# A change to a kernel

A Trainium2 kernel in raw Bass. Each change is traced through the code before it is run; then its result is given, and at the end why.

## The inputs

From the reference program:

~~~python
D_MODEL = 1024
BATCH = 1
SEQ = 256
DEPTH = 2
D_MIX = 2 * D_MODEL
SSD_WIDTH = D_MIX // 2
SSD_HEAD_DIM = 64
SSD_HEADS = SSD_WIDTH // SSD_HEAD_DIM
SSD_GROUPS = 2
SSD_STATE = 64
SSD_CONV = 4
SSD_CHUNK = 128
D_XBC = SSD_WIDTH + 2 * SSD_GROUPS * SSD_STATE
D_SSD_IN = SSD_WIDTH + D_XBC + SSD_HEADS
MLSTM_WIDTH = D_MIX // 4
MLSTM_HEAD_DIM = 128
MLSTM_HEADS = MLSTM_WIDTH // MLSTM_HEAD_DIM
MLSTM_CONV = 4
MLSTM_CHUNK = 128
D_MLSTM_IN = 2 * MLSTM_WIDTH + 2 * MLSTM_HEADS
RWKV_WIDTH = D_MIX // 4
RWKV_HEAD_DIM = 64
RWKV_HEADS = RWKV_WIDTH // RWKV_HEAD_DIM
RWKV_DECAY_RANK = 64
RWKV_AAA_RANK = 64
RWKV_GATE_RANK = 128
D_RWKV_IN = 3 * RWKV_WIDTH + RWKV_DECAY_RANK + RWKV_AAA_RANK + RWKV_GATE_RANK
D_IN = D_SSD_IN + D_MLSTM_IN + D_RWKV_IN
D_FF = 2816
FFN_HALF = 0.5
EPS = 1e-6
RWKV_GN_EPS = 64e-5
_first_inputs = first_inputs
_narrow_inputs = first_inputs
DEPTH_2 = 1
ATTN_WIDTH = D_MODEL // 2
CONV_WIDTH = D_MODEL - ATTN_WIDTH
HEAD_DIM = 64
CONV_K = 3
def setup_inputs(seed=0):
    out = dict(first_inputs(seed))
    for name, value in second_inputs(seed + 1).items():
        if name != "x":
            out[name + "_2"] = value
    return out
def setup_inputs(seed=0):
    import zlib
    import numpy as np
    out = dict(_drawn_inputs(seed))
    spreads = {}
    factors = {}
    for name, (base, spread) in spreads.items():
        noise = np.random.default_rng([zlib.crc32(name.encode()), seed]).standard_normal(out[name].shape)
        drawn = base * np.exp(spread * noise) if base else spread * noise
        out[name] = jnp.asarray(drawn.astype(out[name].dtype))
    for name, factor in factors.items():
        out[name] = (out[name] * factor).astype(out[name].dtype)
    return out
~~~

## The kernel

This version passes the check below. Parts that the changes do not touch are left out, as marked.

~~~python
from contextlib import ExitStack
import numpy as np
import concourse.bass as bass
from concourse import mybir
F32 = mybir.dt.float32
I32 = mybir.dt.int32
F32R = mybir.dt.float32r
ALU = mybir.AluOpType
ACT = mybir.ActivationFunctionType
AX = mybir.AxisListType
T = 256
D = 1024
KT = D // 128
FF = 2816
NF = FF // 128
DEPTH = 2
SLOT = 2048
NSLOT = 3
AHEAD = 3
# ... lines 20 to 23 left out
LOGW = float(-np.exp(-0.5))
def columns(spec):
    at, out = 0, {}
# ... lines 27 to 30 left out
LAYER_SPEC = [
# ... lines 32 to 36 left out
LC, LN = columns(LAYER_SPEC)
SECOND_SPEC = [
# ... lines 39 to 41 left out
SC, SN = columns(SECOND_SPEC)
CONST_SPEC = [
    ("id", 128), ("ones", 128), ("bones", 128), ("cen", 128), ("b2", 2), ("m0", 128), ("gs", 128), ("gi", 256),
    ("lm", 7 * 128), ("al", 384),
]
CC, CN = columns(CONST_SPEC)
# ... lines 48 to 71 stand in the diff
            + [SSD_X + 128 * i for i in range(8)] + [ML0 + 512 + 128 * i for i in range(4)] + [128 * i for i in range(8)])
class Signal:
    known = False
    def __init__(self, sem):
        self.sem, self.n, self.at = sem, 0, {}
    def up(self, *event):
        self.n += 1
        if event:
            self.at[event] = self.n
        return self.sem, 1
    def on(self, *event):
        return self.sem, self.at[event] if Signal.known else 1
    def last(self):
        return self.sem, self.n
    def clear(self):
        self.n, self.at = 0, {}
class Blank:
    def wait_ge(self, sem, n):
        return self
    def then_inc(self, sem, n):
        return self
    def matmul(self, *a, **k):
        return self
    def transpose(self, *a, **k):
        return self
    def activation(self, *a, **k):
        return self
    def tensor_tensor(self, *a, **k):
        return self
    def tensor_scalar(self, *a, **k):
        return self
    def scalar_tensor_tensor(self, *a, **k):
        return self
# ... lines 105 to 112 left out
    def memset(self, *a, **k):
        return self
# ... lines 115 to 118 left out
        self.do, self.passed = engine, {}
    def wait_ge(self, sem, n):
        if n > self.passed.get(id(sem), 0):
            self.passed[id(sem)] = n
            self.do.wait_ge(sem, n)
# ... lines 124 to 126 left out
        before = len(out)
# ... lines 128 to 185 left out
def hybrid_kernel(nc, xin, wst, lp, sp2, cst, out):
    ctx = ExitStack()
    with ctx:
        def sb(name, shape, dt=F32):
            return ctx.enter_context(nc.sbuf_tensor(name, shape, dt))
        def sem(name):
            return ctx.enter_context(nc.semaphore(name))
# ... lines 193 to 196 left out
        in_pe, in_act, in_dve, in_pool = sig("in_pe"), sig("in_act"), sig("in_dve"), sig("in_pool")
        w_act, w_dve, w_pool = sig("w_act"), sig("w_dve"), sig("w_pool")
        f_pe, f_act, f_dve, f_pool = sig("f_pe"), sig("f_act"), sig("f_dve"), sig("f_pool")
        p_pe, p_act, p_dve, p_pool = sig("p_pe"), sig("p_act"), sig("p_dve"), sig("p_pool")
        s_pe, s_act, s_dve, s_pool = sig("s_pe"), sig("s_act"), sig("s_dve"), sig("s_pool")
        r_pe, r_act, r_dve, r_pool = sig("r_pe"), sig("r_act"), sig("r_dve"), sig("r_pool")
        l_pe, l_act, l_dve = ([sig(f"l_{n}{j}") for j in range(4)] for n in ("pe", "act", "dve"))
        d_pe, d_act, d_dve, d_pool = sig("d_pe"), sig("d_act"), sig("d_dve"), sig("d_pool")
        o_pe, o_act, o_dve, o_pool = sig("o_pe"), sig("o_act"), sig("o_dve"), sig("o_pool")
# ... lines 206 to 209 left out
        c_dve, m_act, m_dve = sig("c_dve"), sig("m_act"), sig("m_dve")
        s_c, s_c2, s_x, s_v, s_lp, s_sp, s_out = (sem(n) for n in ("s_c", "s_c2", "s_x", "s_v", "s_lp", "s_sp", "s_out"))
        s_slot = [sem(f"s_slot{i}") for i in range(NSLOT)]
        bank = [ctx.enter_context(nc.psum_tensor(f"bank{i}", [128, 512], F32)) for i in range(8)]
        ring = sb("ring", [128, NSLOT, SLOT])
        X = sb("X", [128, KT, T])
        XN = sb("XN", [128, KT, T])
        LP = sb("LP", [128, LN])
        SP2 = sb("SP2", [128, SN])
        C = sb("C", [128, CC["gs"]])
# ... lines 220 to 223 left out
        SM = sb("SM", [128, 192])
        SQ = sb("SQ", [128, 2, T])
        ACC = sb("ACC", [128, T])
        MOD = sb("MOD", [128, 72])
        KP = sb("KP", [128, 80])
        with ExitStack() as part_a:
            def sa(name, shape, dt=F32):
                return part_a.enter_context(nc.sbuf_tensor(name, shape, dt))
            LATE = sa("LATE", [128, 16 * T])
            RV = sa("RV", [128, 2 * 2304])
            ML = sa("ML", [128, 1411])
            XP = sa("XP", [128, 3, T + 3])
# ... lines 236 to 242 stand in the diff
            COL = sa("COL", [128, 512])
            XM = sa("XM", [128, 4, T + 3])
            UP = sa("UP", [128, 3, T + 1])
            XC = sa("XC", [128, 12, T])
            RW = sa("RW", [128, 8 * T])
            Y = sa("Y", [128, 16, T])
# ... lines 249 to 255 stand in the diff
        with ExitStack() as part_b:
            def sf(name, shape, dt=F32):
                return part_b.enter_context(nc.sbuf_tensor(name, shape, dt))
            WH = sf("WH", [128, AHEAD, SLOT], F32R)
            WL = sf("WL", [128, AHEAD, SLOT], F32R)
            XNH = sf("XNH", [128, KT, T + 2], F32R)
            XNL = sf("XNL", [128, KT, T + 2], F32R)
            with ExitStack() as part_c:
                HT = part_c.enter_context(nc.sbuf_tensor("HT", [128, 3, T], F32))
                GT = part_c.enter_context(nc.sbuf_tensor("GT", [128, 2, T], F32))
                FP = part_c.enter_context(nc.sbuf_tensor("FP", [128, 4, T + 2], F32))
# ... lines 267 to 272 stand in the diff
            RV2 = sf("RV2", [128, 3072])
            XP2 = sf("XP2", [128, 3, T + 2])
# ... lines 275 to 277 left out
        ones = C[:, CC["ones"]:CC["ones"] + 128]
# ... lines 279 to 282 left out
        def lpc(name, i=0, p=slice(0, 128)):
            return LP[p, LC[name] + i:LC[name] + i + 1]
# ... lines 285 to 290 stand in the diff
        place = {key: i for i, key in enumerate(plan)}
        splits = [i for i, (name, l, what) in enumerate(plan) if in_parts(name, what)]
        turn = {i: q for q, i in enumerate(splits)}
# ... lines 294 to 305 left out
        def turn_of(name, l, what):
            return turn[place[name, l, what]]
        def used(q):
            name, l, what = plan[splits[q]]
# ... lines 310 to 317 left out
        def pool_low(q):
            if q < AHEAD:
                return False
            name, l, what = plan[splits[q - AHEAD]]
# ... lines 322 to 333 left out
        def landed(i):
            return s_slot[i % NSLOT], 16 * (i // NSLOT + 1)
        def freed(i):
# ... lines 337 to 343 stand in the diff
            if not in_turn(q, free):
                return
            n, i = width(q), splits[q]
            if q >= AHEAD and not free:
                e.wait_ge(*used(q - AHEAD))
            e.wait_ge(*landed(i))
            e.do.activation(WH[:, slot[q], 0:n], ring[:, i % NSLOT, 0:n], ACT.Copy).then_inc(*w_act.up("high", q))
# ... lines 351 to 355 left out
        def dve_low(e, q, free=False):
            if in_turn(q, free) and not pool_low(q):
                low_part(e, w_dve, q)
# ... lines 359 to 366 left out
        def dve_rsqrt(e, signal, src, n, scale, bias, at, event, floor=False):
# ... lines 368 to 436 left out
        def pe_masks(e):
            e.wait_ge(s_c2, 16 * 10)
            e.wait_ge(*f_dve.on("add", 0, KT - 1))
            for half in range(2):
                p = slice(64 * half, 64 * half + 64)
                m = e.do.matmul(bank[7][p, 0:64], K64[p, 1, :], K64[p, 0, :], start=True, stop=True)
            m.then_inc(*in_pe.up("lt0"))
        def act_masks(e):
# ... lines 445 to 450 stand in the diff
        def sums_on(f):
            if f == 0:
                return in_pool.on("sum", KT - 2), in_act.on("sq", KT - 1)
            return o_pool.on("sum", f // 2, KT - 2) if f in (1, 3) else f_pool.on("sum", f - 1, KT - 2), (
# ... lines 455 to 461 left out
        def pe_ffn(e, f):
            gu, dn, l = ffn_names(f)
            for j in range(NF):
# ... lines 465 to 475 left out
                for h in range(2):
                    for k in range(KT):
                        if j + h == 0:
                            e.wait_ge(*x_low_on(f, k))
                            if f == 0:
                                e.wait_ge(*(w_dve.on("first half") if k < 4 else low_on(q)))
# ... lines 482 to 487 stand in the diff
                    e.wait_ge(s_c, 16)
                    if f == 2:
                        e.wait_ge(*f_dve.on("add", f - 1, 6))
                    pe_rstd_sums(e, f_pe, ("sums", f), bank[6], [(ACC[:, :], SQ[:, 1, :])])
                if f < 4 and j == root_at(f) + 1:
# ... lines 493 to 495 left out
                    pe_rows(e, f_pe, ("rows", f), bank[7], row)
            for n in range(KT):
                b = bank[n]
# ... lines 499 to 504 stand in the diff
                    for k in range(11):
                        kk = 11 * h + k
                        if n == 0:
# ... lines 508 to 513 stand in the diff
            e.wait_ge(*f_dve.on("h", f, j))
            e.do.activation(HH[:, j, :], HT[:, j % 3, :], ACT.Copy).then_inc(*f_act.up("hh", f, j))
        def act_ffn(e, f):
# ... lines 517 to 523 stand in the diff
                    e.do.activation(ACC[:, :], bank[7][:, 0:T], ACT.Copy).then_inc(*f_act.up("rstd", f))
                if f == 4:
# ... lines 526 to 608 left out
        def dve_ffn(e, f):
            gu, dn, l = ffn_names(f)
            if f == 4:
                e.wait_ge(*b_act.on("xnh2", 0))
                e.do.memset(FP[:, :, 0:2], 0.0).then_inc(*f_dve.up("pads"))
# ... lines 614 to 620 stand in the diff
                if f < 4 and j == root_at(f):
                    e.wait_ge(*f_pe.on("sums", f))
# ... lines 623 to 639 left out
            for n in range(KT):
                for h in range(2):
                    if h == 1:
# ... lines 643 to 649 left out
                        if f < 4:
                            e.wait_ge(*f_act.on("xnh", f, n))
                            e.do.scalar_tensor_tensor(XNL[:, n, 0:T], X[:, n, :], next_scale(f, n), XNH[:, n, 0:T].bitcast(F32),
# ... lines 653 to 658 stand in the diff
        def pool_ffn(e, f):
# ... lines 660 to 669 stand in the diff
                if f == 3:
                    e.wait_ge(*f_act.on("sq2", n))
                    if n == 0:
                        e.do.tensor_copy(FA[:, 2, :], FA[:, 0, :]).then_inc(*f_pool.up("sum2", n))
# ... lines 674 to 679 stand in the diff
        def landed_lp(l):
# ... lines 681 to 685 left out
        def fl(x):
            return x.rearrange("p n t -> p (n t)")
        def h2(x):
            return x.rearrange("p (h t) -> p h t", h=2)
        us, r_, k_, v_ = tiles(0, 14), tiles(0, 4), tiles(4, 4), tiles(8, 4)
        lw, cu, aa, kn = (late(4 * i) for i in range(4))
        p64 = slice(0, 64)
        rate, mst, scl, w0h, a0h, oka, mid, gf1, m2 = (KP[:, a:b] for a, b in (
            (0, 1), (1, 2), (2, 14), (14, 18), (18, 22), (22, 26), (26, 42), (42, 50), (50, 54)))
        def conved(ch):
# ... lines 696 to 703 stand in the diff
            return 28 <= i < 40
# ... lines 705 to 715 left out
        def pe_proj(e, l):
            f = 2 * l
            for i in range(43):
                n, s, b = i // 2, i % 2, tile_bank(i)
                for half in range(2):
                    if i < 40 and half == 0:
                        if i < 4:
                            e.wait_ge(*f_dve.on("add", f, 2 + i))
                        elif i < 14:
                            e.wait_ge(*p_dve.on("first", l, i - 4))
                        elif i < 16:
# ... lines 727 to 734 stand in the diff
                            e.wait_ge(*landed(place["w_in", l, ("two", n)]))
                            e.wait_ge(*p_dve.on("normed", l, 4))
                    if i < 40:
                        for kt in range(4 * half, 4 * half + 4):
# ... lines 739 to 743 left out
                            else:
                                wt = ring[:, place["w_in", l, ("two", n)] % NSLOT, :]
# ... lines 746 to 748 left out
                    if half and i == 0:
                        e.wait_ge(*f_pool.on("sum", f, KT - 2))
                        e.wait_ge(*f_act.on("sq", f, KT - 1))
                        e.wait_ge(*f_dve.on("add", f, 0))
                        pe_rstd_sums(e, p_pe, ("sums", l), bank[0], [(ACC[:, :], SQ[:, 1, :])])
                    if half and i == 2:
# ... lines 755 to 769 stand in the diff
                yield
                if split_at(i):
                    act_high(e, turn_of("w_in", l, ("two", i // 2)) + AHEAD)
# ... lines 773 to 785 stand in the diff
                        e.wait_ge(*p_dve.on("xpads", l))
                    if i >= 21:
                        e.wait_ge(*p_dve.on("second", l, i - 3))
                    wn, wb, bn, nt = taps(i)
                    e.do.activation(padded(i)[:, 3:T + 3], tile_bank(i)[:, 0:T], ACT.Copy).then_inc(*p_act.up())
                    e.do.activation(conved(channel(i)), tile_bank(i)[:, 0:T], ACT.Identity, scale=lpc(wn, 3 * nt + wb), bias=lpc(bn, wb)).then_inc(
                        *p_act.up("first", l, i))
                if is_gate(i):
                    e.do.activation(Y[:, gate(i), :], tile_bank(i)[:, 0:T], ACT.Copy, scale=0.5).then_inc(*p_act.up())
# ... lines 795 to 800 stand in the diff
            e.do.tensor_tensor(UP[:, i % 3, 1:T + 1], tile_bank(i)[:, 0:T], ACC[:, :], ALU.mult).then_inc(*p_dve.up("first", l, i))
# ... lines 802 to 809 stand in the diff
                wn, wb, bn, nt = taps(i)
                e.wait_ge(*p_act.on("first", l, i))
                for tap in range(3):
                    if tap:
                        e.wait_ge(*p_dve.last())
                    e.do.scalar_tensor_tensor(o, q[:, tap:tap + T], lpc(wn, tap * nt + wb), o, ALU.mult, ALU.add).then_inc(
                        *(p_dve.up("second", l, i) if tap == 2 else p_dve.up()))
            else:
                o, q = gate(i), TT2[:, i % 3, :]
                e.wait_ge(*p_act.on("first", l, i))
                if o < 8:
                    e.do.scalar_tensor_tensor(Y[:, o, :], q, 1.0, Y[:, o, :], ALU.add, ALU.mult).then_inc(*p_dve.up("second", l, i))
                else:
                    e.do.tensor_scalar(Y[:, o, :], q, 0.5, 0.5, ALU.mult, ALU.add).then_inc(*p_dve.up("second", l, i))
        def dve_start(e, l):
            e.wait_ge(*landed_lp(l))
            e.do.memset(XM[:, :, 0:3], 0.0).then_inc(*p_dve.up())
# ... lines 827 to 832 stand in the diff
            for i in range(43):
                yield
                if split_at(i):
                    dve_low(e, turn_of("w_in", l, ("two", i // 2)) + AHEAD)
                if i == 0:
                    e.wait_ge(*p_pe.on("sums", l))
# ... lines 839 to 854 left out
                    dve_first(e, l, i)
# ... lines 856 to 900 stand in the diff
        up = UP[:, :, :].rearrange("p n t -> p (n t)")
        mq, mk, kt0, qw = up[:, 0:256], up[:, 256:512], up[:, 512:640], up[:, 640:768]
        ww, wi, emt = ML[:, 0:256], ML[:, 256:384], ML[:, 384:640]
        cT, den, vw, vt_ = ML[:, 640:768], ML[:, 768:1024], ML[:, 1024:1152], ML[:, 1152:1408]
# ... lines 905 to 1087 left out
            e.do.tensor_tensor(ex, nmm, cum, ALU.subtract).then_inc(*s_dve.up("rows", l))
# ... lines 1089 to 1156 left out
        sq_, rx_ = RV[:, 0:1024], RV[:, 1024:2048]
        e1 = YV[:, 0:1024]
        yv = YV[:, 0:1024].rearrange("p (n t) -> p n t", t=T)
        ST = YV[:, 1024:1280]
        cu4 = cu.rearrange("p n (c t) -> p n c t", c=4)
        scl3, mid4 = scl.rearrange("p (n c) -> p n c", c=3), mid.rearrange("p (n c) -> p n c", c=4)
# ... lines 1163 to 1168 stand in the diff
                s = slice(hb + 128 * j, hb + 128 * j + 128)
                if j == 0:
                    e.wait_ge(*r_act.on("wl", l))
                e.wait_ge(*p_dve.on("first", l, 10 + j))
                e.do.matmul(bank[2 + j][:, 0:T], LP[0:64, s], wl[0:64, :], start=True, stop=True).then_inc(*r_pe.up())
# ... lines 1174 to 1180 stand in the diff
                e.do.matmul(bank[2 + j][:, 0:T], LP[:, at:at + 128], gl, start=True, stop=True).then_inc(*r_pe.up("g", l, j))
            yield
            yield
            e.wait_ge(*r_act.on("g", l, 0))
            for j in range(4):
                e.wait_ge(*r_act.on("sq", l, j))
# ... lines 1187 to 1193 left out
            for j in range(4):
# ... lines 1195 to 1201 left out
                m.then_inc(*r_pe.up("bx", l, j))
                yield
# ... lines 1204 to 1226 stand in the diff
            for j in range(4):
                e.wait_ge(*r_dve.on("lw", l, j))
                e.do.activation(lw[:, j, :], lw[:, j, :], ACT.Exp).then_inc(*r_act.up("lw", l, j))
                e.do.activation(e1[:, j * T:j * T + T], cu[:, j, :], ACT.Exp).then_inc(*r_act.up())
                e.do.activation(cu[:, j, :], cu[:, j, :], ACT.Exp, scale=-1.0).then_inc(*r_act.up("cu", l, j))
            yield
# ... lines 1233 to 1252 stand in the diff
            rn = dve_rsqrt(e, r_dve, bank[2][:, 0:16], 16, 1.0, 1e-12, 8, ("keys", l), floor=True)
            e.wait_ge(*r_dve.last())
            e.do.tensor_copy(rx_.rearrange("p (n d) -> p n d", d=64), rn.unsqueeze(2).to_broadcast([128, 16, 64])).then_inc(*r_dve.up("rx", l))
# ... lines 1256 to 1263 stand in the diff
            yield
            for j in range(4):
                b = bank[2 + j]
                e.wait_ge(*r_pe.on("bx", l, j))
                e.do.tensor_tensor(Y[:, 12 + j, :], b[:, 0:T], v_[:, j, :], ALU.mult).then_inc(*r_dve.up())
                e.do.tensor_tensor(kn[:, j, :], kn[:, j, :], b[:, T:2 * T], ALU.mult).then_inc(*r_dve.up())
                e.wait_ge(*r_dve.last())
                e.do.tensor_tensor(aa[:, j, :], aa[:, j, :], kn[:, j, :], ALU.mult).then_inc(*r_dve.up("aa", l, j))
# ... lines 1272 to 1282 left out
                e.do.tensor_tensor(lw[:, j, :], cu[:, j, :], lw[:, j, :], ALU.subtract).then_inc(*r_dve.up("lw", l, j))
# ... lines 1284 to 1296 left out
        half = (slice(0, 64), slice(64, 128))
# ... lines 1298 to 1500 left out
                e.do.scalar_tensor_tensor(yv[:, j, :], bank[2 + j][:, 0:T], lpc("lw", j), GG[:, j, :], ALU.mult, ALU.mult).then_inc(
                    *r_dve.up("lw gg", l, j))
# ... lines 1503 to 1748 left out
        def pe_ahead(e, l):
            yield
# ... lines 1751 to 1758 stand in the diff
            yield
# ... lines 1760 to 1776 left out
                e.do.tensor_tensor(X[:, n, :], bank[n][:, 0:T], X[:, n, :], ALU.add).then_inc(*o_dve.up("add", l, n))
# ... lines 1778 to 1786 left out
        def dve_condition(e):
            e.wait_ge(s_sp, 16)
            e.do.tensor_copy(MOD[:, 56:64], SP2[:, SC["c"]:SC["c"] + 8]).then_inc(*m_dve.up("c"))
            e.wait_ge(*m_act.on("tanh"))
            e.do.tensor_scalar(MOD[:, 56:64], MOD[:, 56:64], 0.5, None, ALU.mult).then_inc(*m_dve.up())
            e.wait_ge(*m_dve.last())
            e.do.scalar_tensor_tensor(MOD[:, 48:56], MOD[:, 48:56], 1.0, MOD[:, 56:64], ALU.add, ALU.mult).then_inc(*m_dve.up("mod"))
        def act_condition(e):
# ... lines 1795 to 1803 stand in the diff
            e.do.tensor_scalar(fwv, fwv, 0.5, None, ALU.mult).then_inc(*m_dve.up())
            fbv = SP2[:, SC["fb"] + 22:SC["fb"] + 44]
            e.do.tensor_scalar(fbv, fbv, 0.5, None, ALU.mult).then_inc(*m_dve.up("scales"))
            e.wait_ge(*m_dve.last())
# ... lines 1808 to 1824 left out
                e.wait_ge(*(f_dve.on("add", 3, i) if i < 4 else q_act.on("tile", i - 2 if i >= 6 else i - 4)))
# ... lines 1826 to 1873 left out
        def act_bias2(e, i):
# ... lines 1875 to 1877 left out
            bias = SM[:, 168 + i % 2:169 + i % 2]
# ... lines 1879 to 1881 left out
        def dve_project2(e):
            b = bank[6]
            for i in range(24):
                yield
                if i == 0:
# ... lines 1887 to 1889 left out
                    e.wait_ge(*b_dve.last())
                    e.do.scalar_tensor_tensor(m2[:, 2:4], m2[:, 0:2], EPS, m2[:, 2:4], ALU.mult, ALU.add).then_inc(*b_dve.up())
# ... lines 1892 to 1897 stand in the diff
                if 4 <= i < 8:
                    for k in (2 * i - 8, 2 * i - 7):
# ... lines 1900 to 2002 left out
        def pe_norm2(e, i):
            b, sq = bank[6 + i], norm_squares(i)
# ... lines 2005 to 2075 left out
        def act_out2(e):
            for m in range(KT):
                e.wait_ge(*b_dve.on("add", m))
# ... lines 2079 to 2092 stand in the diff
                e.wait_ge(*b_act.on("sq", m))
                pool_sum(e, b_pool, m, ("sum", m))
# ... lines 2095 to 2104 left out
        def dve_norm_mid(e):
# ... lines 2106 to 2108 left out
            for k in range(KT):
                e.do.scalar_tensor_tensor(X[:, k, :], X2[:, k, :], g2[:, k:k + 1], bank[7][:, 0:T], ALU.mult, ALU.mult).then_inc(*b_dve.up("normed", k))
# ... lines 2111 to 2117 stand in the diff
                *b_dve.up("xnl2", k))
        def act_norm_mid(e):
            for k in range(KT):
                e.wait_ge(*b_dve.on("normed", k))
# ... lines 2122 to 2127 stand in the diff
                e.do.tensor_tensor(XNL[:, k, 0:T], X[:, k, :], XNH[:, k, 0:T].bitcast(F32), ALU.subtract).then_inc(*b_pool.up("xnl2", k))
        def dve_norm_end(e):
# ... lines 2130 to 2262 left out
        def _(engine):
            tensor(Issue(engine))
        @blk.scalar
        def _(engine):
            scalar(Issue(engine))
        @blk.vector
        def _(engine):
            vector(Issue(engine))
        @blk.gpsimd
        def _(engine):
            gpsimd(Issue(engine))
        @blk.sync
        def _(engine):
# ... lines 2276 to 2279 left out
def lay_weights(w):
    plan = blocks()
    out = np.zeros((len(plan), 128, SLOT), np.float32)
    for i, (name, l, what) in enumerate(plan):
        a = w[name][l]
        kind = what[0]
        rows = a.reshape(-1, 128, a.shape[1])
        if kind == "pair":
            half, j = a.shape[1] // 2, what[1]
# ... lines 2289 to 2308 left out
    for n, key in (("wq", "mlstm_wq"), ("wk", "mlstm_wk"), ("wv", "mlstm_wv")):
# ... lines 2310 to 2321 left out
    for n, key in (("n1", "ffn1_norm"), ("nm", "mix_norm"), ("n2", "ffn2_norm"), ("sw", "ssd_conv_w"), ("mw", "mlstm_conv_w"),
                   ("sb", "ssd_conv_b"), ("mb", "mlstm_conv_b"), ("sn", "ssd_norm"), ("mn", "mlstm_norm"),
                   ("mu", "rwkv_shift_mu"), ("w0", "rwkv_w0"), ("a0", "rwkv_a0"), ("kk", "rwkv_k_k"), ("ka", "rwkv_k_a"),
                   ("rk", "rwkv_r_k"), ("lw", "rwkv_ln_w"), ("lb", "rwkv_ln_b")):
# ... lines 2326 to 2353 left out
    def put(name, v, at=0):
# ... lines 2355 to 2390 left out
~~~

## The check

Each version is built for the chip and then run in the instruction-level simulator with its race detector on. The run must end, and the outputs must be finite and agree with the reference within bounds. A version can fail by a data race, a semaphore race, a deadlock, NaN or inf, wrong values, a read of memory that it has not written, or a refusal by the build. The simulator fills memory that was never written with NaN and refuses most reads of bytes that still belong to an earlier tile.

## Change 1, to the kernel above

~~~diff
--- before.py
+++ after.py
@@ -48,24 +48,29 @@
 IN2_ORDER = [0, 2, 1, 3, 4, 5, 6, 8, 10, 7, 9, 11]
 def in2_at(d, j):
     return 2 * IN2_ORDER.index(2 * d + j // 2) + j % 2
+ADA_UP, ADA_DOWN = (8, 14, 20), (1, 3, 5)
 def in_parts(name, what):
     return name != "w_ada_2" and not (name == "w_in" and what[1] >= EARLY)
 def blocks():
     out = []
-    def ffn(gu, dn, l):
-        out.extend((gu, l, ("pair", j)) for j in range(NF))
-        out.extend((dn, l, ("rows", n, h)) for n in range(KT) for h in range(2))
+    def ffn(f, gu, dn, l):
+        for j in range(NF):
+            out.append((gu, l, ("pair", j)))
+            if f < 4 and j in ADA_UP:
+                out.append(("w_ada_2", 0, ("two", 6 * f + ADA_UP.index(j))))
+        for n in range(KT):
+            out.append((dn, l, ("rows", n, 0)))
+            if f < 4 and n in ADA_DOWN:
+                out.append(("w_ada_2", 0, ("two", 6 * f + 3 + ADA_DOWN.index(n))))
+            out.append((dn, l, ("rows", n, 1)))
     for l in range(DEPTH):
-        ffn("ffn1_w_gate_up", "ffn1_w_down", l)
-        for n in range(20):
-            out.append(("w_in", l, ("two", n)))
-            if n >= 8:
-                out.append(("w_ada_2", 0, ("two", 12 * l + n - 8)))
+        ffn(2 * l, "ffn1_w_gate_up", "ffn1_w_down", l)
+        out.extend(("w_in", l, ("two", n)) for n in range(20))
         out.extend(("w_out", l, ("deep", n)) for n in range(KT))
-        ffn("ffn2_w_gate_up", "ffn2_w_down", l)
+        ffn(2 * l + 1, "ffn2_w_gate_up", "ffn2_w_down", l)
     out.extend(("w_in_2", 0, ("two", n)) for n in IN2_ORDER)
     out.extend(("w_out_2", 0, ("two", n)) for n in range(4))
-    ffn("w_up_2", "w_down_2", 0)
+    ffn(4, "w_up_2", "w_down_2", 0)
     return out
 SSD_X, SSD_DT, ML0, ML_IF, RW0 = 1024, 2304, 2320, 3344, 3352
 IN_TILES = ([RW0 + 128 * i for i in range(14)] + [ML0 + 128 * i for i in range(4)] + [2048, 2176]
@@ -236,7 +241,7 @@
             YV = sa("YV", [128, 1344])
             GG = sa("GG", [128, 4, T])
             MS = sa("MS", [128, 2192])
-            AD = sa("AD", [128, 2, T])
+            GAP = sa("GAP", [128, 2, T])
             BC = sa("BC", [128, 2, T])
             XE = sa("XE", [128, 2048])
             BIG = sa("BIG", [128, 16 * T])
@@ -249,7 +254,7 @@
         with ExitStack() as part_d:
             def sr(name, shape):
                 return part_d.enter_context(nc.sbuf_tensor(name, shape, F32R))
-            for i, q in enumerate((LATE, RV, ML, XP, YV, GG, MS, AD, BC)):
+            for i, q in enumerate((LATE, RV, ML, XP, YV, GG, MS, GAP, BC)):
                 sr(f"skip{i}", list(q.shape))
             XEr, BIGr, _, XMr, _, XCr = (sr(n, list(q.shape)) for n, q in (
                 ("XEr", XE), ("BIGr", BIG), ("skip9", COL), ("XMr", XM), ("skip10", UP), ("XCr", XC)))
@@ -267,6 +272,7 @@
                 FA = part_c.enter_context(nc.sbuf_tensor("FA", [128, 4, T], F32))
                 HH = part_c.enter_context(nc.sbuf_tensor("HH", [128, NF, T], F32R))
                 HL = part_c.enter_context(nc.sbuf_tensor("HL", [128, NF, T], F32R))
+                AD = part_c.enter_context(nc.sbuf_tensor("AD", [128, 2, T], F32))
             with ExitStack() as part_e:
                 BIG2r = part_e.enter_context(nc.sbuf_tensor("BIG2r", [128, 24 * T], F32R))
             BIG2 = sf("BIG2", [128, 24 * T])
@@ -285,6 +291,7 @@
         def spc(name, i=0):
             return SP2[:, SC[name] + i:SC[name] + i + 1]
         X2 = XN
+        own = SM[:, 172:186]
         sh1, sc1, gt1, sh2, sc2, gt2 = (MOD[:, 8 * i:8 * i + 8] for i in range(6))
         g1, g2 = MOD[:, 56:64], MOD[:, 64:72]
         plan = blocks()
@@ -337,7 +344,7 @@
             name, l, what = plan[i]
             if i in turn:
                 return low_on(turn[i])
-            return p_pool.on("ada", what[1] // 12, what[1] % 12 + 8) if name == "w_ada_2" else p_pe.on("tile", l, 2 * what[1] + 1)
+            return f_pool.on("ada", what[1] // 6, what[1] % 6) if name == "w_ada_2" else p_pe.on("tile", l, 2 * what[1] + 1)
         def in_turn(q, free):
             return q < len(splits) and (free or plan[splits[q]][0] != "w_out" or plan[splits[q - AHEAD]][0] == "w_out")
         def act_high(e, q, free=False):
@@ -445,6 +452,8 @@
             e.wait_ge(*in_pe.on("lt0"))
             e.do.activation(lt0, bank[7][:, 0:64], ACT.Copy).then_inc(*in_act.up("lt0"))
         def pool_masks(e):
+            e.do.memset(SM[:, 186:187], 0.5).then_inc(*in_pool.up())
+            e.do.memset(SM[:, 187:188], 0.5 * LOGW).then_inc(*in_pool.up())
             e.do.memset(BEGINS[:, :], 1.0).then_inc(*in_pool.up())
             e.wait_ge(*in_pool.last())
             e.do.memset(BEGINS.rearrange("p (c t) -> p c t", c=4)[:, :, 0:1], 0.0).then_inc(*in_pool.up("begins"))
@@ -482,6 +491,8 @@
                         at = k * 256 + h * 128
                         m = three(e, b[:, h * T:h * T + T], q, slice(at, at + 128), XNH[:, k, 0:T], XNL[:, k, 0:T], k == 0, k == KT - 1)
                 m.then_inc(*f_pe.up("gu", f, j))
+                if f < 4 and j in ADA_UP:
+                    pe_ada(e, f, ADA_UP.index(j))
                 if f < 4 and j == root_at(f):
                     e.wait_ge(*sums_on(f)[0])
                     e.wait_ge(*sums_on(f)[1])
@@ -499,6 +510,8 @@
                 last = 18 + n if n < 4 else 12 + n
                 if n < 6:
                     e.wait_ge(*(f_act.on("taken", f, last) if f == 4 else f_dve.on("taken", f, last)))
+                elif n == 7 and f < 4:
+                    e.wait_ge(*f_dve.on("ada", f))
                 for h in range(2):
                     q = turn_of(dn, l, ("rows", n, h))
                     e.wait_ge(*low_on(q))
@@ -508,6 +521,33 @@
                             e.wait_ge(*f_pool.on("hl", f, kk))
                         m = three(e, b[:, 0:T], q, slice(k * 128, k * 128 + 128), HH[:, kk, :], HL[:, kk, :], kk == 0, kk == NF - 1)
                     m.then_inc(*f_pe.up("dn", f, n, h))
+                if f < 4 and n in ADA_DOWN:
+                    pe_ada(e, f, 3 + ADA_DOWN.index(n))
+        def pe_ada(e, f, n):
+            e.wait_ge(*f_pool.on("ada", f, n))
+            for s in range(2):
+                at = 256 + 2 * n + s
+                m = e.do.matmul(bank[7][:, at:at + 1], AD[:, n % 2, 128 * s:128 * s + 128], ones[:, 0:1], start=True, stop=True)
+            m.then_inc(*f_pe.up("ada", f, n))
+        def dve_ada(e, f):
+            e.wait_ge(*f_pe.on("ada", f, 5))
+            at = SC["bada"] + 12 * f
+            e.do.tensor_tensor(MOD[:, 12 * f:12 * f + 12], bank[7][:, 256:268], SP2[:, at:at + 12], ALU.add).then_inc(*f_dve.up("ada", f))
+        def pool_ada(e, f, n):
+            at = place["w_ada_2", 0, ("two", 6 * f + n)]
+            wt = ring[:, at % NSLOT, :]
+            e.wait_ge(*landed(at))
+            e.wait_ge(*m_dve.on("mod"))
+            for p in range(4):
+                q = wt.rearrange("p (k n) -> p k n", k=KT)[:, 2 * p:2 * p + 2, :]
+                e.do.tensor_tensor(q, q, MOD[:, 48 + 2 * p:50 + 2 * p].unsqueeze(2).to_broadcast([128, 2, 256]), ALU.mult).then_inc(*f_pool.up())
+            for p in range(1, 4):
+                e.wait_ge(*f_pool.last())
+                e.do.tensor_tensor(wt[:, 0:512], wt[:, 0:512], wt[:, 512 * p:512 * p + 512], ALU.add).then_inc(*f_pool.up())
+            if n >= 2:
+                e.wait_ge(*f_pe.on("ada", f, n - 2))
+            e.wait_ge(*f_pool.last())
+            e.do.tensor_tensor(AD[:, n % 2, :], wt[:, 0:256], wt[:, 256:512], ALU.add).then_inc(*f_pool.up("ada", f, n))
         def next_scale(f, n):
             return gf1[:, n:n + 1] if f == 3 else lpc("n1" if f == 1 else "nm", n)
         def act_hidden(e, f, j):
@@ -517,7 +557,7 @@
             gu, dn, l = ffn_names(f)
             for j in range(NF):
                 act_high(e, turn_of(gu, l, ("pair", j)) + AHEAD)
-                if f == 0 and j == 8:
+                if f == 0 and j == 3:
                     act_condition(e)
                 if f < 4 and j == root_at(f) + 1:
                     e.wait_ge(*f_pe.on("rows", f))
@@ -614,7 +654,7 @@
                 e.wait_ge(*f_dve.last())
             for j in range(NF):
                 dve_low(e, turn_of(gu, l, ("pair", j)) + AHEAD)
-                if f == 0 and j == 8:
+                if f == 0 and j == 3:
                     dve_condition(e)
                 if f < 4 and j < root_at(f):
                     continue
@@ -653,6 +693,8 @@
                                                    ALU.mult, ALU.subtract).then_inc(*f_dve.up("xnl", f, n))
                     q = turn_of(dn, l, ("rows", n, h)) + AHEAD
                     dve_low(e, q)
+                if n == 6 and f < 4:
+                    dve_ada(e, f)
         def pool_hidden(e, f, j):
             e.wait_ge(*f_act.on("hh", f, j))
             e.do.tensor_tensor(HL[:, j, :], HT[:, j % 3, :], HH[:, j, :].bitcast(F32), ALU.subtract).then_inc(*f_pool.up("hl", f, j))
@@ -660,10 +702,14 @@
             gu, dn, l = ffn_names(f)
             for j in range(NF):
                 pool_low_part(e, turn_of(gu, l, ("pair", j)) + AHEAD)
+                if f < 4 and j + 3 in ADA_UP:
+                    pool_ada(e, f, ADA_UP.index(j + 3))
                 if j >= 2:
                     pool_hidden(e, f, j - 2)
             pool_hidden(e, f, NF - 2)
             pool_hidden(e, f, NF - 1)
+            if f < 4:
+                pool_ada(e, f, 3)
             for n in range(KT):
                 e.wait_ge(*f_act.on("sq", f, n))
                 pool_sum(e, f_pool, n, ("sum", f, n))
@@ -674,6 +720,8 @@
                     elif n < KT - 1:
                         e.wait_ge(*f_pool.last())
                         e.do.tensor_tensor(FA[:, 2, :], FA[:, 2, :], FA[:, n % 2, :], ALU.add).then_inc(*f_pool.up("sum2", n))
+                if f < 4 and n in (0, 2):
+                    pool_ada(e, f, 4 + n // 2)
                 for h in range(2):
                     q = turn_of(dn, l, ("rows", n, h)) + AHEAD
                     pool_low_part(e, q)
@@ -696,8 +744,6 @@
             return XC[:, ch, :] if ch < 8 else BC[:, ch - 8, :] if ch < 10 else XC[:, ch - 2, :]
         def tile_bank(i):
             return bank[2 + i % 4] if i < 14 else bank[i % 2]
-        def ada_at(i):
-            return (i - 4) // 2 if i % 2 == 0 and i >= 20 else None
         def is_conv(i):
             return 14 <= i < 28
         def is_gate(i):
@@ -727,8 +773,6 @@
                             e.wait_ge(*p_act.on("rstd", l))
                         else:
                             e.wait_ge(*p_act.on("first", l, i - 2))
-                            if ada_at(i - 2) is not None:
-                                e.wait_ge(*p_dve.on("ada", l, ada_at(i - 2)))
                         if n < EARLY:
                             e.wait_ge(*low_on(turn_of("w_in", l, ("two", n))))
                         else:
@@ -755,15 +799,6 @@
                         e.wait_ge(*p_dve.on("rstd", l))
                         e.wait_ge(*f_dve.on("add", f, 1))
                         pe_rows(e, p_pe, ("rows", l), bank[1], row)
-                    if half and ada_at(i) is not None:
-                        n = ada_at(i)
-                        if i >= 40:
-                            e.wait_ge(*p_act.on("first", l, 38))
-                            e.wait_ge(*p_dve.on("ada", l, n - 1))
-                        e.wait_ge(*p_pool.on("ada", l, n))
-                        for s in range(2):
-                            m = e.do.matmul(bank[0][:, 256 + s:257 + s], AD[:, n % 2, 128 * s:128 * s + 128], ones[:, 0:1], start=True, stop=True)
-                        m.then_inc(*p_pe.up("ada", l, n))
                     yield
         def act_proj(e, l):
             for i in range(43):
@@ -773,13 +808,15 @@
                 if i == 2:
                     e.wait_ge(*p_pe.on("rows", l))
                     e.do.activation(ACC[:, :], bank[1][:, 0:T], ACT.Copy).then_inc(*p_act.up("rstd", l))
+                if i == 2:
+                    act_own(e, l, 0)
+                if 2 <= i < 15:
+                    act_own(e, l, i - 1)
                 if is_conv(i - 2):
                     e.wait_ge(*p_dve.on("second", l, i - 2))
                     e.do.activation(TT2[:, (i - 2) % 3, :], conved(channel(i - 2)), ACT.Tanh).then_inc(*p_act.up("third", l, i - 2))
                 if is_conv(i) or is_gate(i):
                     e.wait_ge(*p_pe.on("tile", l, i))
-                    if ada_at(i) is not None:
-                        e.wait_ge(*p_pe.on("ada", l, ada_at(i)))
                 if is_conv(i):
                     e.wait_ge(*p_dve.on("start", l))
                     if i >= 18:
@@ -795,6 +832,9 @@
                     e.wait_ge(*p_dve.on("fourth" if i < 31 else "second", l, i - 3))
                     e.do.activation(TT2[:, i % 3, :], tile_bank(i)[:, 0:T], ACT.Tanh, scale=0.5).then_inc(*p_act.up("first", l, i))
                 yield
+        def act_own(e, l, i):
+            e.wait_ge(*p_dve.on("first", l, i))
+            e.do.activation(us[:, i, :], UP[:, i % 3, 1:T + 1], ACT.Copy, scale=own[:, i:i + 1]).then_inc(*p_act.up("own", l, i))
         def dve_first(e, l, i):
             e.wait_ge(*p_pe.on("tile", l, i))
             e.wait_ge(*p_act.on("rstd", l))
@@ -802,8 +842,8 @@
         def dve_second(e, l, i):
             if i < 14:
                 o = us[:, i, :]
-                e.wait_ge(*p_pool.on("sub", l, i))
-                e.do.scalar_tensor_tensor(o, o, lpc("mu", i), UP[:, i % 3, 1:T + 1], ALU.mult, ALU.add).then_inc(*p_dve.up("second", l, i))
+                e.wait_ge(*p_act.on("own", l, i))
+                e.do.scalar_tensor_tensor(o, UP[:, i % 3, 0:T], lpc("mu", i), o, ALU.mult, ALU.add).then_inc(*p_dve.up("second", l, i))
             elif i < 28:
                 ch, q = channel(i), padded(i)
                 o = conved(ch)
@@ -827,6 +867,7 @@
             e.do.memset(UP[:, :, 0:1], 0.0).then_inc(*p_dve.up())
             for i in range(3):
                 e.do.memset(RW[64:128, i * T:i * T + T], 0.0).then_inc(*p_dve.up())
+            e.do.tensor_scalar(own, LP[:, LC["mu"]:LC["mu"] + 14], -1.0, 1.0, ALU.mult, ALU.add).then_inc(*p_dve.up())
             e.do.tensor_scalar(LP[:, LC["sw"]:LC["sn"]], LP[:, LC["sw"]:LC["sn"]], 0.5, None, ALU.mult).then_inc(*p_dve.up("start", l))
             e.wait_ge(*p_dve.last())
         def dve_proj(e, l):
@@ -856,45 +897,12 @@
                 if i == 13:
                     e.wait_ge(*p_pe.on("tile", l, 13))
                     e.do.memset(XP[:, :, 0:3], 0.0).then_inc(*p_dve.up("xpads", l))
-                if ada_at(i) is not None:
-                    n = 12 * l + ada_at(i) - 8
-                    e.wait_ge(*p_pe.on("ada", l, ada_at(i)))
-                    if i < 40:
-                        e.wait_ge(*p_act.on("first", l, i))
-                    e.do.tensor_tensor(MOD[:, 2 * n:2 * n + 2], bank[0][:, 256:258], SP2[:, SC["bada"] + 2 * n:SC["bada"] + 2 * n + 2],
-                                       ALU.add).then_inc(*p_dve.up("ada", l, ada_at(i)))
-                yield
-        def pool_sub(e, l, i):
-            e.wait_ge(*p_dve.on("first", l, i))
-            e.do.tensor_tensor(us[:, i, :], UP[:, i % 3, 0:T], UP[:, i % 3, 1:T + 1], ALU.subtract).then_inc(*p_pool.up("sub", l, i))
+                yield
         def pool_proj(e, l):
             for step in range(86):
                 i, odd = step // 2, step % 2
                 if odd and split_at(i):
                     pool_low_part(e, turn_of("w_in", l, ("two", i // 2)) + AHEAD)
-                if odd and i == 2:
-                    pool_sub(e, l, 0)
-                if odd and 2 <= i < 15:
-                    pool_sub(e, l, i - 1)
-                n, p = (step - 8) // 4, (step - 4) % 4
-                if p == 0 and 8 <= n < 20:
-                    wt = ring[:, place["w_ada_2", 0, ("two", 12 * l + n - 8)] % NSLOT, :]
-                    if n >= 10:
-                        e.wait_ge(*p_pe.on("ada", l, n - 2))
-                    e.wait_ge(*p_pool.last())
-                    e.do.tensor_tensor(AD[:, n % 2, :], wt[:, 0:256], wt[:, 256:512], ALU.add).then_inc(*p_pool.up("ada", l, n))
-                n = (step - 4) // 4
-                if 8 <= n < 20:
-                    at = place["w_ada_2", 0, ("two", 12 * l + n - 8)]
-                    wt = ring[:, at % NSLOT, :]
-                    q = wt.rearrange("p (k n) -> p k n", k=KT)[:, 2 * p:2 * p + 2, :]
-                    e.wait_ge(*landed(at))
-                    e.wait_ge(*m_dve.on("mod"))
-                    e.do.tensor_tensor(q, q, MOD[:, 48 + 2 * p:50 + 2 * p].unsqueeze(2).to_broadcast([128, 2, 256]),
-                                       ALU.mult).then_inc(*p_pool.up())
-                    if p:
-                        e.wait_ge(*p_pool.last())
-                        e.do.tensor_tensor(wt[:, 0:512], wt[:, 0:512], wt[:, 512 * p:512 * p + 512], ALU.add).then_inc(*p_pool.up())
                 yield
         cum, ex, nmm, z, ab, sft, li, gr = (RW[0:64, i * T:i * T + T] for i in range(8))
         cum2, ex2, nmm2 = (RW[:, i * T:i * T + T] for i in range(3))
@@ -1163,6 +1171,7 @@
         def chunks(x):
             return x.rearrange("p n (c t) -> p (n c) t", c=4)
         wl, gl = us[:, 12, :], us[:, 13, :]
+        halves, rates = SM[:, 186:187], SM[:, 187:188]
         def pe_rwkv(e, l):
             hb = LC["lora"]
             for j in range(4):
@@ -1174,7 +1183,7 @@
                 e.wait_ge(*r_pe.last())
                 e.do.matmul(bank[2 + j][:, T:2 * T], LP[64:128, s], wl[64:128, :], start=True, stop=True).then_inc(*r_pe.up("lora", l, j))
             yield
-            e.wait_ge(*r_dve.on("gl", l))
+            e.wait_ge(*r_act.on("gl", l))
             for j in range(4):
                 e.wait_ge(*r_act.on("lora", l, j))
                 at = LC["gup"] + 128 * j
@@ -1204,23 +1213,37 @@
             yield
         def act_rwkv(e, l):
             e.wait_ge(*p_dve.on("second", l, 13))
+            e.wait_ge(*in_pool.on("begins"))
             e.do.activation(wl[0:64, :], wl[0:64, :], ACT.Tanh).then_inc(*r_act.up("wl", l))
-            e.do.activation(gl, gl, ACT.Tanh, scale=0.5).then_inc(*r_act.up("gl", l))
+            e.do.activation(gl, gl, ACT.Tanh, scale=0.5).then_inc(*r_act.up())
+            e.wait_ge(*r_act.last())
+            e.do.activation(gl, gl, ACT.Identity, scale=0.5, bias=halves).then_inc(*r_act.up("gl", l))
             e.wait_ge(*r_dve.on("a0h", l))
             for j in range(4):
                 e.wait_ge(*r_pe.on("lora", l, j))
                 e.do.activation(lw[:, j, :], bank[2 + j][:, 0:T], ACT.Tanh, scale=0.5, bias=w0h[:, j:j + 1]).then_inc(*r_act.up())
                 e.do.activation(aa[:, j, :], bank[2 + j][:, T:2 * T], ACT.Tanh, scale=0.5, bias=a0h[:, j:j + 1]).then_inc(*r_act.up("lora", l, j))
+                e.wait_ge(*r_act.last())
+                e.do.activation(lw[:, j, :], lw[:, j, :], ACT.Identity, scale=0.5 * LOGW, bias=rates).then_inc(*r_act.up("rate", l, j))
             yield
             for j in range(4):
                 e.wait_ge(*r_pe.on("g", l, j))
                 e.do.activation(GG[:, j, :], bank[2 + j][:, 0:T], ACT.Copy).then_inc(*r_act.up("g", l, j))
             yield
             for j in range(4):
-                e.wait_ge(*r_dve.on("kn", l, j))
-                e.do.activation(sq_[:, j * T:j * T + T], kn[:, j, :], ACT.Square).then_inc(*r_act.up("sq", l, j))
-            yield
-            for _ in range(7):
+                e.do.activation(sq_[:, j * T:j * T + T], k_[:, j, :], ACT.Square, scale=lpc("kk", j)).then_inc(*r_act.up("sq", l, j))
+            e.do.activation(fl(aa), fl(aa), ACT.Identity, scale=0.5, bias=halves).then_inc(*r_act.up("aa", l))
+            yield
+            for j in range(4):
+                e.do.activation(kn[:, j, :], k_[:, j, :], ACT.Copy, scale=lpc("kk", j)).then_inc(*r_act.up("kn", l, j))
+            yield
+            for j in range(4):
+                e.wait_ge(*r_pe.on("keys", l))
+                e.wait_ge(*r_act.last())
+                e.do.activation(sq_[:, j * T:j * T + T], aa[:, j, :], ACT.Identity, scale=lpc("ka", j), bias=oka[:, j:j + 1]).then_inc(
+                    *r_act.up("key", l, j))
+            yield
+            for _ in range(5):
                 yield
             e.wait_ge(*r_dve.on("scl", l))
             e.do.activation(scl, scl, ACT.Exp).then_inc(*r_act.up("scl", l))
@@ -1233,20 +1256,12 @@
         def dve_rwkv(e, l):
             e.do.tensor_scalar(w0h, LP[:, LC["w0"]:LC["w0"] + 4], 0.5, None, ALU.mult).then_inc(*r_dve.up())
             e.do.tensor_scalar(a0h, LP[:, LC["a0"]:LC["a0"] + 4], 0.5, None, ALU.mult).then_inc(*r_dve.up("a0h", l))
-            e.wait_ge(*r_act.on("gl", l))
-            e.do.tensor_scalar(gl, gl, 0.5, 0.5, ALU.mult, ALU.add).then_inc(*r_dve.up("gl", l))
-            yield
-            e.wait_ge(*r_act.on("lora", l, 3))
-            e.do.tensor_scalar(fl(lw), fl(lw), 0.5 * LOGW, 0.5 * LOGW, ALU.mult, ALU.add).then_inc(*r_dve.up())
-            e.wait_ge(*r_dve.last())
-            e.wait_ge(*in_pool.on("begins"))
+            e.do.tensor_scalar(oka, LP[:, LC["ka"]:LC["ka"] + 4], -1.0, 1.0, ALU.mult, ALU.add).then_inc(*r_dve.up())
+            yield
             for j in range(4):
+                e.wait_ge(*r_act.on("rate", l, j))
                 e.do.tensor_tensor_scan(cu[:, j, :], BEGINS[:, :], lw[:, j, :], 0.0, ALU.mult, ALU.add).then_inc(*r_dve.up("cu", l))
             yield
-            e.do.tensor_scalar(fl(aa), fl(aa), 0.5, 0.5, ALU.mult, ALU.add).then_inc(*r_dve.up())
-            e.do.tensor_scalar(oka, LP[:, LC["ka"]:LC["ka"] + 4], -1.0, 1.0, ALU.mult, ALU.add).then_inc(*r_dve.up())
-            for j in range(4):
-                e.do.tensor_scalar(kn[:, j, :], k_[:, j, :], lpc("kk", j), None, ALU.mult).then_inc(*r_dve.up("kn", l, j))
             yield
             yield
             e.wait_ge(*r_pe.on("keys", l))
@@ -1256,8 +1271,7 @@
             yield
             for j in range(4):
                 q = sq_[:, j * T:j * T + T]
-                e.do.tensor_scalar(q, aa[:, j, :], lpc("ka", j), oka[:, j:j + 1], ALU.mult, ALU.add).then_inc(*r_dve.up())
-                e.wait_ge(*r_dve.last())
+                e.wait_ge(*r_act.on("key", l, j))
                 e.do.tensor_tensor(k_[:, j, :], k_[:, j, :], q, ALU.mult).then_inc(*r_dve.up())
                 e.wait_ge(*r_dve.last())
                 e.do.scalar_tensor_tensor(q, r_[:, j, :], lpc("rk", j), k_[:, j, :], ALU.mult, ALU.mult).then_inc(*r_dve.up("rk", l))
@@ -1751,8 +1765,6 @@
             for n in range(2):
                 e.wait_ge(*low_on(out_turn(l, n)))
                 e.wait_ge(*p_act.on("first", l, 38 + n))
-                if n == 0:
-                    e.wait_ge(*p_dve.on("ada", l, 19))
                 pe_out_part(e, l, n, 0, 12)
                 yield
             yield
@@ -1795,9 +1807,8 @@
             e.wait_ge(*m_dve.on("c"))
             e.do.activation(MOD[:, 48:56], MOD[:, 56:64], ACT.Tanh, scale=0.5).then_inc(*m_act.up("tanh"))
         def dve_scales(e):
-            e.wait_ge(*p_dve.on("ada", 1, 19))
+            e.wait_ge(*f_dve.on("ada", 2))
             e.do.scalar_tensor_tensor(g1, sc1, 1.0, SP2[:, SC["gm"]:SC["gm"] + 8], ALU.add, ALU.mult).then_inc(*m_dve.up())
-            e.do.scalar_tensor_tensor(g2, sc2, 1.0, SP2[:, SC["gf"]:SC["gf"] + 8], ALU.add, ALU.mult).then_inc(*m_dve.up())
             e.wait_ge(*m_dve.last())
             e.do.tensor_tensor(gf1, g1, SP2[:, SC["fn"]:SC["fn"] + 8], ALU.mult).then_inc(*m_dve.up())
             fwv = SP2[:, SC["fw"]:SC["fw"] + 132].rearrange("p (k n) -> p k n", k=3)[:, :, 22:44]
@@ -1892,6 +1903,8 @@
                     e.wait_ge(*b_dve.last())
                     dve_rsqrt(e, b_dve, m2, 4, 1.0, 0.0, 152, ("rstd",))
                 if i == 2:
+                    e.wait_ge(*f_dve.on("ada", 3))
+                    e.do.scalar_tensor_tensor(g2, sc2, 1.0, SP2[:, SC["gf"]:SC["gf"] + 8], ALU.add, ALU.mult).then_inc(*m_dve.up("g2"))
                     dve_tile2(e, 0)
                 if i >= 2:
                     dve_tile2(e, i - 1)
@@ -2079,14 +2092,14 @@
                 if m >= 2:
                     e.wait_ge(*b_pool.on("sum", m - 2))
                 e.do.activation(SQ[:, m % 2, :], X2[:, m, :], ACT.Square).then_inc(*b_act.up("sq", m))
-                if m % 2:
+                if m in (1, 3):
                     act_high(e, turn_of("w_out_2", 0, ("two", m // 2)) + AHEAD)
         def dve_out2(e):
             for m in range(KT):
                 e.wait_ge(*b_pe.on("out", m))
                 e.do.scalar_tensor_tensor(X2[:, m, :], bank[m % 6][:, 0:T], gt1[:, m:m + 1], X2[:, m, :], ALU.mult, ALU.add).then_inc(
                     *b_dve.up("add", m))
-                if m % 2 and m < 7:
+                if m in (1, 3):
                     dve_low(e, turn_of("w_out_2", 0, ("two", m // 2)) + AHEAD)
         def pool_out2(e):
             for m in range(KT):
@@ -2111,7 +2124,8 @@
                 if k % 2 and k > 1:
                     x_low2(e, k - 3)
             x_low2(e, KT - 2)
-            dve_low(e, turn_of("w_out_2", 0, ("two", 3)) + AHEAD)
+            for n in (2, 3):
+                dve_low(e, turn_of("w_out_2", 0, ("two", n)) + AHEAD)
         def x_low2(e, k):
             e.wait_ge(*b_act.on("xnh2", k))
             e.do.scalar_tensor_tensor(XNL[:, k, 0:T], X[:, k, :], sh2[:, k:k + 1], XNH[:, k, 0:T].bitcast(F32), ALU.add, ALU.subtract).then_inc(
@@ -2122,6 +2136,8 @@
                 e.do.activation(XNH[:, k, 0:T], X[:, k, :], ACT.Identity, bias=sh2[:, k:k + 1]).then_inc(*b_act.up("xnh2", k))
                 if k % 2:
                     e.do.activation(X[:, k, :], X[:, k, :], ACT.Identity, bias=sh2[:, k:k + 1]).then_inc(*b_act.up("x", k))
+            for n in (2, 3):
+                act_high(e, turn_of("w_out_2", 0, ("two", n)) + AHEAD)
         def pool_norm_mid(e):
             for k in range(1, KT, 2):
                 e.wait_ge(*b_act.on("x", k))
~~~

### Trace

1. Hunks in order.
- `ADA_UP, ADA_DOWN` and `blocks()`: the 24 `w_ada_2` blocks move from `w_in` into FFNs f = 0..3, six each.
- `AD` leaves part_a, where `GAP` of the same shape takes its place, and becomes the last buffer of part_c. The skip list is renamed to match.
- `own = SM[:, 172:186]`; `freed` now uses `f_pool.on("ada", ...)`; `pool_masks` writes SM columns 186 and 187.
- `pe_ffn`: `pe_ada` on bank 7, columns 256..267, and a wait before n = 7. `dve_ada` and `pool_ada` are new.
- `act_condition` and `dve_condition` move from j = 8 to j = 3.
- Projection: ada code is removed; Pool's `pool_sub` becomes ACT's `act_own`.
- RWKV: several DVE affine ops move to ACT.
- `g2` moves to `dve_project2`; the split calls for `turn_of("w_out_2", 0, ("two", n)) + AHEAD` with n = 2, 3 are now in norm_mid (on DVE, n = 3 was there already).

2. Numbering. The old index was `12 * l + n - 8`, covering 0..23. The new one is 6f + k with f = 0..3 and k = 0..5, also 0..23. `freed` inverts it with `what[1] // 6` and `% 6`. Bank column 256 + 2k + s goes to `MOD[:, 12 * f:12 * f + 12]`, so MOD column 2(6f + k) + s, as before. For f = 3 that is 36..47, below the c vector at 48, which Pool still reads. The numbering agrees.

3. Where does the new AD lie? In fp32 words from the common base of part_a and part_b, before any padding: WH and WL end at 12288, XNH and XNL at 16416, HT 17184, GT 17696, FP 18728, FA 19752, HH 25384, HL 31016, so AD is 31016..31528. In part_a, RW ends at 30059 and Y covers 30059..34155, so AD lies over Y tiles 3..5, and part_c still ends below part_a.
- If PE still reads Y for w_out, can Pool write AD in f = 1 then? `pool_ada(e, f, 0)` runs at j = 5, after j = 4's `pool_hidden(e, f, 2)`, which waits `f_act.on("hh", f, 2)`. That follows `h`, hence gate-up matmuls issued after w_out. MATMULs complete in program order, so any such reads by PE are over.
- At the other end, the gate writes to Y wait for projection tiles, which follow the last `pe_ada` on PE.

4. AD double buffering. Trip n = 0 fills AD[0], n = 1 AD[1], and n = 2 waits `f_pe.on("ada", f, n - 2)`. Between FFNs, Pool reaches the next f only through PE work after ada 5. The in-place products and folds have `f_pool.last()` between them. Ordered.

5. Bank 7. Gate-up tiles use six banks (`last = 18 + n`), leaving 6 for sums and 7 for rows.
- Could `pe_ada` at j = 8 meet ACT's copy `ACC <- bank[7]`? PE at j = 6 needs bank 0 emptied, which comes after DVE has the rstd held in ACC. The wait itself is in left-out lines, but six banks force it by then.
- The reading `dve_ada` at n = 6 waits ada 5, and PE's n = 7 waits `f_dve.on("ada", f)`. `pe_ada` runs after n = 1, 3, 5, never inside an open bank-7 group, and each of its matmuls is start and stop, so cleared has_written bits harm nothing.

6. Ring with three slots, gate-up part. In f = 0, ada 0 is plan index 9 and its slot needs index 6, pair 6, split at j = 3. Pool asks at j = 5, after its `pool_low_part` call for pair 8. Pair 11, index 12, needs ada 0 and is split at j = 8; PE at j = 8 needs ada 0, already produced by Pool. No cycle here.

7. Ring, down part. Order: rows(0,0), (0,1), (1,0), ada3, (1,1), (2,0), (2,1), (3,0), ada4. Ada3 needs rows(0,0), split at j = 19.
- Ada4 needs rows(2,0), split at n = 0, h = 1. Pool calls `pool_ada(e, f, 4 + n // 2)` at n = 0 before its own h loop. If DVE makes that low part, nothing blocks. If `pool_low` gives rows(1,1) or (2,0) to Pool, Pool would wait for a block that its own later instruction must free.
- Ada5 at n = 2 has the same relation to rows(3,1) and (4,0).
- The conditions in `pool_low` are left out, so this cannot be decided either way.

8. Condition at j = 3. ACT waits `c` from DVE's j = 3. One form of cycle would have DVE stop before its `dve_condition` for an ACT value produced after `act_condition`, for example with root_at(0) = 2 and an rstd wait there. Both are left out. The printed part is acyclic: `c`, `tanh`, `mod`, then Pool at j = 5.

9. `act_own`. Old: mu(prev − cur) + cur. New: own·cur + mu·prev with own = 1 − mu. ACT waits `p_dve.on("first", l, i)`, a later count of the semaphore on which `own` was signalled. DVE's second waits `own`, and program order keeps first(i + 3) behind second(i), so ACT's read of UP[i % 3] is over before it is overwritten. Printed SM users (8.., 152.., 168..169) leave 172..187 alone as far as can be seen.

10. RWKV. `halves` and `rates` precede `begins` on the same Pool semaphore, and ACT waits `begins`. DVE's removed `begins` wait is covered through `rate`. The affine factors are 0.5 and 0.5·LOGW as before. `key` waits `keys` (PE has read sq_) and `r_act.last()`. DVE waits `key`, a later count than `kn` and `aa`, so both have landed.
- Is `oka` ordered? DVE writes it one count after `a0h`, and ACT waits only `a0h` before using it as bias in `key`. The printed path `r_pe.on("keys", l)` rests on `r_act`, not on DVE's later count. Four yields lie between, with SSD and mLSTM work on ACT that may carry a later DVE wait, but that interleaving is left out. This stays the thinnest printed order.

11. Removed projection waits: those on `ada` guarded bank 0 columns 256 and 257, which nothing in the projection writes now, or `AD`, which the projection no longer uses; the one in `pe_ahead` goes likewise.

12. `g2` follows `f_dve.on("ada", 3)`, and its reader `dve_norm_mid` comes after DVE's waits in `dve_rsqrt` on its own later counts. `dve_scales` waits ada 2, which covers sc1 (columns 8..15, from f = 0 and 1). The moved split calls come after all xnh2 on ACT, and x_low2 does not need them, so no cycle.

13. Weighing. Two places could fail: Pool's low-part share around ada4 and ada5 (a hang), and `oka` (a data race). Neither is proved by printed lines. The riskiest new access that does close is AD over Y, by the `f_act.on("hh", f, j)` wait. The forecast is a pass, with a hang the main alternative.

Verdict before the run: it passes the check (chance of passing: 60 in 100).

### Result

The version passed the check.

## Why change 1 passed

A near version failed with a data race:

~~~text
RaceCondition: Single-core race (core 0)
WRITE(XNL) without proper synchronization with prior op READ(XEr) which is PE instruction #3700, but this WRITE is only synchronized with PE instructions through #3685.
Prior Instruction I-4118 :  PE Matmult out=[dt.float32@bank7_set:[[512, 128], [1, 256]]] in=[dt.float32r@XEr_set:[[2048, 128], [1, 256]], dt.float32r@WL_set+2048:[[6144, 128], [1, 128]]] start_tensor_calc=False stop_tensor_calc=False tile_size=(128, 128) tile_position=(0, 0) 
[cut]
~~~

From that version to this one:

~~~diff
--- before.py
+++ after.py
@@ -242,4 +242,5 @@
             GG = sa("GG", [128, 4, T])
             MS = sa("MS", [128, 2192])
+            GAP = sa("GAP", [128, 2, T])
             BC = sa("BC", [128, 2, T])
             XE = sa("XE", [128, 2048])
@@ -254,5 +255,5 @@
             def sr(name, shape):
                 return part_d.enter_context(nc.sbuf_tensor(name, shape, F32R))
-            for i, q in enumerate((LATE, RV, ML, XP, YV, GG, MS, BC)):
+            for i, q in enumerate((LATE, RV, ML, XP, YV, GG, MS, GAP, BC)):
                 sr(f"skip{i}", list(q.shape))
             XEr, BIGr, _, XMr, _, XCr = (sr(n, list(q.shape)) for n, q in (
~~~

The break that the near version shows is an address shift. `AD` moves to part_c, and without a replacement every buffer after `MS` in part_a would drop by 512 words per partition.

Part_a and part_b appear to share a base. Summing the printed shapes without padding, `MS` ends at 15452. With `GAP = sa("GAP", [128, 2, T])`, `GAP` ends at 15964, `BC` at 16476, and `XE` starts there. `XNL` covers 14352 to 16416, so `XE` is clear of it by 60 words.

Without `GAP`, `XE` starts at 15964 and its first 452 words lie on `XNL`: most of tile 6 and all of tile 7. The near version lacks exactly that line and its entry in the skip list `for i, q in enumerate((LATE, RV, ML, XP, YV, GG, MS, GAP, BC)):`, which keeps the `XEr` view on `XE`.

The message fits: a matmul, PE #3700, into bank7 reads `XEr` from its start, while a write to `XNL` is ordered only through PE #3685. The writer's engine and line are not named. The matmul is likely one of the last w_out tile; the printed lines do not show that.

The deciding rule, that a write must be ordered after earlier reads of the same bytes, comes from the message. The addresses come from the code. The relocated `AD` lies over `Y` tiles 3 to 5, and the run reported no race there.

The trace in hindsight. The forecast was right. Step 3 came nearest: its sums are right, but it asked only about `AD` over `Y` and never asked what `GAP` protects, which is the real risk. Its words "PE still reads Y for w_out" are unsupported, since the w_out reads are left out.

Step 2 is false at "the c vector at 48": c is copied to `MOD[:, 56:64]`, and columns 48 to 55 hold the product signalled as `mod`.

Step 5 rested on left-out waits, step 7 on `pool_low`, step 8 on `root_at`, step 9 on the order of `dve_first` and `dve_second` in left-out lines of `dve_proj`, and step 10 on an unseen interleaving. The pass shows no hang from step 7 and no reported race on `oka` in the simulator. It settles nothing about the chip.

To carry over. When a buffer is moved out of a memory scope that overlays another, re-add the addresses of every buffer after it and check what each now overlaps, not only where the moved buffer lands.
